# A change to a kernel

A Trainium2 kernel in Tile. Each change is traced through the code before it is run; then its result is given, and at the end why.

## The inputs

From the reference program:

~~~python
D_MODEL = 1024
BATCH = 1
SEQ = 2048
DEPTH = 1
CHUNK = 64
N_MIXERS = 2
N_RWKV = (DEPTH + N_MIXERS - 1) // N_MIXERS
N_GLA = DEPTH // N_MIXERS
D_FF = 4 * D_MODEL
NORM_EPS = 1e-5
RWKV_HEAD = 64
RWKV_HEADS = D_MODEL // RWKV_HEAD
N_SHIFT_MIX = 6
DECAY_LORA = max(32, int(round(1.8 * D_MODEL ** 0.5 / 32)) * 32)
A_LORA = max(32, int(round(1.8 * D_MODEL ** 0.5 / 32)) * 32)
GATE_LORA = max(32, int(round(0.6 * D_MODEL ** 0.8 / 32)) * 32)
GN_EPS = 1e-5 * RWKV_HEAD
GLA_HEADS = 4
GLA_QK = D_MODEL // 2
GLA_V = D_MODEL
GLA_DK = GLA_QK // GLA_HEADS
GLA_DV = GLA_V // GLA_HEADS
GLA_GATE_LORA = 16
GLA_GATE_NORMALIZER = 16.0
GLA_IN = 2 * GLA_QK + 2 * GLA_V + GLA_GATE_LORA
kernel_name = "rwkv7_gla_interleaved_hybrid"
_drawn_inputs = setup_inputs
def setup_inputs(seed: int = 0) -> dict:
    key = jax.random.key(seed)
    ks = jax.random.split(key, 32)
    f32 = jnp.float32
    def nrm(k, shape, scale):
        return jax.random.normal(k, shape, f32) * scale
    D = D_MODEL
    return {
        "x": nrm(ks[0], (BATCH, SEQ, D), 1.0),
        "norm_mix_g": 1.0 + nrm(ks[1], (DEPTH, D), 0.02),
        "norm_ffn_g": 1.0 + nrm(ks[2], (DEPTH, D), 0.02),
        "mlp_up": nrm(ks[3], (DEPTH, D, D_FF), D ** -0.5),
        "mlp_down": nrm(ks[4], (DEPTH, D_FF, D), D_FF ** -0.5),
        "rwkv_mu": jax.random.uniform(ks[5], (N_RWKV, N_SHIFT_MIX, D), f32),
        "rwkv_w_rkv": nrm(ks[6], (N_RWKV, 3, D, D), D ** -0.5),
        "rwkv_w0": nrm(ks[7], (N_RWKV, D), 1.0),
        "rwkv_w1": nrm(ks[8], (N_RWKV, D, DECAY_LORA), D ** -0.5),
        "rwkv_w2": nrm(ks[9], (N_RWKV, DECAY_LORA, D), 0.1 * DECAY_LORA ** -0.5),
        "rwkv_a0": nrm(ks[10], (N_RWKV, D), 0.1),
        "rwkv_a1": nrm(ks[11], (N_RWKV, D, A_LORA), D ** -0.5),
        "rwkv_a2": nrm(ks[12], (N_RWKV, A_LORA, D), 0.1 * A_LORA ** -0.5),
        "rwkv_g1": nrm(ks[13], (N_RWKV, D, GATE_LORA), D ** -0.5),
        "rwkv_g2": nrm(ks[14], (N_RWKV, GATE_LORA, D), GATE_LORA ** -0.5),
        "rwkv_k_k": 0.85 + nrm(ks[15], (N_RWKV, D), 0.02),
        "rwkv_k_a": 1.0 + nrm(ks[16], (N_RWKV, D), 0.02),
        "rwkv_r_k": nrm(ks[17], (N_RWKV, RWKV_HEADS, RWKV_HEAD), 0.1),
        "rwkv_lnx_w": 1.0 + nrm(ks[18], (N_RWKV, D), 0.02),
        "rwkv_lnx_b": nrm(ks[19], (N_RWKV, D), 0.02),
        "rwkv_w_o": nrm(ks[20], (N_RWKV, D, D), D ** -0.5),
        "gla_w_in": nrm(ks[21], (N_GLA, D, GLA_IN), D ** -0.5),
        "gla_w_gk2": nrm(ks[22], (N_GLA, GLA_GATE_LORA, GLA_QK), GLA_GATE_LORA ** -0.5),
        "gla_b_gk2": nrm(ks[23], (N_GLA, GLA_QK), 0.1),
        "gla_gnorm_g": 1.0 + nrm(ks[24], (N_GLA, GLA_DV), 0.02),
        "gla_w_o": nrm(ks[25], (N_GLA, GLA_V, D), GLA_V ** -0.5),
        "final_g": 1.0 + nrm(ks[26], (D,), 0.02),
    }
def setup_inputs(seed=0):
    import zlib
    import numpy as np
    out = dict(_drawn_inputs(seed))
    spreads = {}
    factors = {'norm_ffn_g': 9.527,
     'rwkv_w1': 8.0,
     'rwkv_w2': 8.0,
     'rwkv_k_k': 200.0,
     'rwkv_k_a': 5.045,
     'rwkv_lnx_w': 43.894,
     'rwkv_lnx_b': 40.767,
     'final_g': 22.292}
    for name, (base, spread) in spreads.items():
        noise = np.random.default_rng([zlib.crc32(name.encode()), seed]).standard_normal(out[name].shape)
        drawn = base * np.exp(spread * noise) if base else spread * noise
        out[name] = __import__('jax').numpy.asarray(drawn.astype(out[name].dtype))
    for name, factor in factors.items():
        out[name] = (out[name] * factor).astype(out[name].dtype)
    return out
~~~

## The kernel

This version passes the check below. Parts that the changes do not touch are left out, as marked.

~~~python
import math
from contextlib import ExitStack
import concourse.bass as bass
import concourse.tile as tile
from concourse import mybir
from concourse.masks import make_identity
from concourse._compat import with_exitstack
F32 = mybir.dt.float32
F32R = mybir.dt.float32r
AF = mybir.ActivationFunctionType
ALU = mybir.AluOpType
AX = mybir.AxisListType
PSUM = bass.MemoryType.PSUM
DRAM = bass.MemoryType.DRAM
P = 128
T = 2048
D = 1024
KT = D // P
FT = 4 * D // P
NH = 16
TB = 512
NB = T // TB
WIN = 128
NWB = TB // WIN
CH = 32
NC = WIN // CH
KAPPA = math.exp(-0.5)
SHIFT = KAPPA * WIN / 2
NORM_EPS = 1e-5
GN_EPS = 1e-5 * 64
(V_G, V_MR, V_MK, V_MV, V_MW, V_MA, V_MG, V_W0, V_A0, V_KK, V_KA, V_RK, V_FFN, V_FIN) = range(14)
@with_exitstack
def trunk(ctx: ExitStack, tc, xn, xt, vecs, lnw, lnb, wr, wk, wv, w1a1, w2, a2,
          g1m, g1t, g2m, g2t, wo, up, down, outT):
    nc = tc.nc
    const = ctx.enter_context(tc.tile_pool(name="const", bufs=1))
    dram = ctx.enter_context(tc.tile_pool(name="dram", bufs=1, space=DRAM))
    ident = const.tile([P, P], F32, tag="ident", name="ident")
    make_identity(nc, ident)
    id4 = const.tile([P, 32], F32, tag="id4", name="id4")
    for q in range(4):
        nc.gpsimd.tensor_copy(id4[32 * q:32 * q + 32], ident[32 * q:32 * q + 32, 32 * q:32 * q + 32])
    vec = const.tile([P, 14, KT], F32, tag="vec", name="vec")
    nc.sync.dma_start(vec, vecs)
    d_ar = [dram.tile([NWB, P, KT, NC, 64], F32, tag=f"d_ar{i}", name=f"d_ar{i}") for i in range(NB)]
    d_bk = [dram.tile([NWB, P, KT, NC, 64], F32, tag=f"d_bk{i}", name=f"d_bk{i}") for i in range(NB)]
    d_ec = [dram.tile([P, KT, NWB], F32, tag=f"d_ec{i}", name=f"d_ec{i}") for i in range(NB)]
    d_v = [dram.tile([TB, 2, 512], F32, tag=f"d_v{i}", name=f"d_v{i}") for i in range(NB)]
    d_bon = [dram.tile([P, NWB, 16], F32, tag=f"d_bon{i}", name=f"d_bon{i}") for i in range(NB)]
    d_g = [dram.tile([TB, 2, 512], F32, tag=f"d_g{i}", name=f"d_g{i}") for i in range(NB)]
    d_hn = [dram.tile([P, KT, TB + 1], F32, tag=f"d_hn{i}", name=f"d_hn{i}") for i in range(NB)]
    class Env:
        def __init__(self, sb, ps, **k):
            self.sb, self.ps = sb, ps
            self.__dict__.update(k)
    def wload(e, src, name, rows=P, cols=512, dup=False, tag="w", pool=None):
        bufs = e.wb if tag == "w" else 2
        raw = e.sb.tile([P, 512], F32, tag="wraw", name=f"{name}_w", bufs=e.wr)
        if dup:
            nc.sync.dma_start(raw[0:rows, 0:cols], src)
            nc.sync.dma_start(raw[rows:2 * rows, 0:cols], src)
            rows = 2 * rows
        else:
            nc.sync.dma_start(raw[0:rows, 0:cols], src)
        hi = (pool or e.sb).tile([P, 512], F32R, tag=tag + "h", name=f"{name}_wh", bufs=bufs)
        lo = (pool or e.sb).tile([P, 512], F32R, tag=tag + "l", name=f"{name}_wl", bufs=bufs)
        nc.scalar.copy(hi[0:rows, 0:cols], raw[0:rows, 0:cols])
        nc.vector.tensor_tensor(lo[0:rows, 0:cols], raw[0:rows, 0:cols], hi[0:rows, 0:cols], ALU.subtract)
        return hi, lo
    def mm3(out, lhs, rhs, first, last):
        nc.tensor.matmul(out, lhs[0], rhs[0], start=first, stop=False)
        nc.tensor.matmul(out, lhs[0], rhs[1], start=False, stop=False)
        nc.tensor.matmul(out, lhs[1], rhs[0], start=False, stop=last)
    def split(e, src, name):
        hi = e.sb.tile([P, TB], F32R, tag="sh", name=f"{name}h", bufs=e.xb)
        lo = e.sb.tile([P, TB], F32R, tag="sl", name=f"{name}l", bufs=e.xb)
        nc.scalar.copy(hi, src)
        nc.vector.tensor_tensor(lo, src, hi, ALU.subtract)
        return hi, lo
    ommu = const.tile([P, 6, KT], F32, tag="ommu", name="ommu")
    nc.vector.tensor_scalar(out=ommu, in0=vec[:, V_MR:V_MR + 6, :], scalar1=-1.0, scalar2=1.0, op0=ALU.mult, op1=ALU.add)
    def mixed(e, hk, vmu, name, parts=True):
        res = []
        for k in range(KT):
            h = hk(k)
            if parts:
                x32 = e.sb.tile([P, TB], F32, tag="t0", name=f"{name}_{k}", bufs=e.tb)
            elif e.xw:
                x32 = e.sb.tile([P, TB], F32, tag="x32", name=f"{name}_{k}", bufs=e.xw)
            else:
                if k == 0:
                    xall = e.sb.tile([P, KT, TB + 1], F32, tag="hn", name=f"{name}_all")
# ... lines 93 to 97 left out
    def wraw(e, src, name, cols=512):
        w = e.sb.tile([P, 512], F32, tag="wraw", name=name, bufs=e.wr)
        nc.sync.dma_start(w[:, 0:cols], src)
        return w
    def reload_hn(e, i, name):
        def hk(k):
            h = e.sb.tile([P, TB + 1], F32, tag="xs", name=f"{name}{i}_{k}", bufs=e.xs)
            nc.sync.dma_start(h, d_hn[i][:, k, :])
            return h
        return hk
    def v_proj(e, i, hk, parts=True):
        xs_ = mixed(e, hk, V_MV, f"xv{i}", parts)
        for par in range(2):
            pv = [e.ps.tile([P, 512], F32, tag="mm", name=f"pv{i}_{par}_{tt}", bufs=e.mm) for tt in range(NWB)]
# ... lines 112 to 120 left out
            for tt in range(NWB):
                vs = e.sb.tile([P, 512], F32, tag="vs", name=f"vs{i}_{par}_{tt}", bufs=2)
                nc.scalar.copy(vs, pv[tt])
                nc.gpsimd.dma_start(d_v[i][tt * P:tt * P + P, par, :], vs)
    def g_proj(e, i, hk):
        xs_ = mixed(e, hk, V_MG, f"xg{i}", False)
        pt = e.ps.tile([P, TB], F32, tag="mm", name=f"pt{i}", bufs=e.mm)
# ... lines 128 to 132 left out
        ts = e.sb.tile([P, TB], F32, tag="t0", name=f"ts{i}", bufs=e.tb)
        nc.scalar.copy(ts, pt)
        pg = e.ps.tile([P, TB], F32, tag="mm", name=f"pg{i}", bufs=e.mm)
# ... lines 136 to 140 left out
        pt = e.ps.tile([P, TB], F32, tag="mm", name=f"pu{i}", bufs=e.mm)
        nc.tensor.matmul(pt[0:32], id4, ts, start=True, stop=True)
        yield
        s32 = e.sb.tile([P, TB], F32, tag="t0", name=f"sg{i}", bufs=e.tb)
        nc.scalar.activation(s32, pg, AF.Sigmoid)
        G = split(e, s32, f"sg{i}")
        t32 = e.sb.tile([P, TB], F32, tag="t0", name=f"st{i}", bufs=e.tb)
        nc.scalar.activation(t32[0:32], pt[0:32], AF.Sigmoid)
        G3 = e.sb.tile([P, TB], F32R, tag="G3", name=f"G3{i}")
# ... lines 150 to 152 left out
        for par in range(2):
            w = wload(e, g2m[par], f"g2{i}_{par}")
            raw = e.sb.tile([P, 512], F32, tag="wraw", name=f"g2t{i}_{par}", bufs=e.wr)
            for q in range(3):
                nc.sync.dma_start(raw[32 * q:32 * q + 32], g2t[par])
            w3 = e.sb.tile([P, 512], F32R, tag="wh", name=f"g23{i}_{par}", bufs=e.wb)
            nc.scalar.copy(w3[0:96], raw[0:96])
            nc.vector.tensor_tensor(w3[64:96], raw[64:96], w3[64:96], ALU.subtract)
            for tt in range(NWB):
                c = slice(tt * P, tt * P + P)
                pm = e.ps.tile([P, 512], F32, tag="mm", name=f"pm{i}_{par}_{tt}", bufs=e.mm)
                mm3(pm, (G[0][:, c], G[1][:, c]), w, True, False)
                nc.tensor.matmul(pm, G3[0:96, c], w3[0:96], start=False, stop=True)
                gs = e.sb.tile([P, 512], F32, tag="vs", name=f"gs{i}_{par}_{tt}", bufs=2)
# ... lines 167 to 170 left out
    am = pm_.enter_context(tc.tile_pool(name="am", bufs=1, side="right"))
    psm = pm_.enter_context(tc.tile_pool(name="psm", bufs=1, space=PSUM, side="right"))
    ae = pe_.enter_context(tc.tile_pool(name="ae", bufs=1))
    pse = pe_.enter_context(tc.tile_pool(name="pse", bufs=1, space=PSUM))
    e = Env(am, psm, wb=3, wr=3, xb=10, tb=3, mm=4, xw=0, xs=2)
    hn = am.tile([P, KT, TB + 1], F32, tag="hn", name="hn")
    nc.gpsimd.memset(hn[:, :, 0:1], 0.0)
    kappa_b = ae.tile([P, 2], F32, tag="kappa_b", name="kappa_b")
    nc.gpsimd.memset(kappa_b[:, 0:1], SHIFT)
    nc.gpsimd.memset(kappa_b[:, 1:2], -SHIFT)
    half = ae.tile([P, 4, KT], F32, tag="half", name="half")
    for n, v in enumerate((V_KK, V_W0, V_A0, V_KA)):
        nc.vector.tensor_scalar_mul(half[:, n, :], vec[:, v, :], 0.5)
    omka = ae.tile([P, KT], F32, tag="omka", name="omka")
    nc.vector.tensor_scalar(out=omka, in0=half[:, 3, :], scalar1=-1.0, scalar2=1.0, op0=ALU.mult, op1=ALU.add)
    ones = ae.tile([P, WIN], F32, tag="ones", name="ones")
    nc.gpsimd.memset(ones, 1.0)
    selk = ae.tile([P, 2, 32], F32, tag="selk", name="selk")
    nc.gpsimd.memset(selk, 0.0)
    for h in range(2):
        for par in range(2):
            nc.gpsimd.memset(selk[64 * par:64 * par + 64, h, 2 * h + par:2 * h + par + 1], 1.0)
    selb = ae.tile([P, KT, P], F32R, tag="selb", name="selb")
    sel16 = ae.tile([P, 2, KT], F32, tag="sel16", name="sel16")
    selb32 = ae.tile([P, KT, 2, 64], F32, tag="ag", name="selb32")
    nc.gpsimd.memset(selb32, 0.0)
    for m in range(KT):
        for par in range(2):
# ... lines 199 to 205 left out
    cum = ae.tile([P, 4, NWB, WIN + 1], F32, tag="cum", name="cum")
# ... lines 207 to 209 left out
    def head(i):
        t0 = i * TB
        ss = am.tile([P, 2, NWB], F32, tag="ss", name=f"ss{i}")
        for tt in range(NWB):
            for hf in range(2):
                xs = am.tile([P, 512], F32, tag="xs", name=f"xs{i}_{tt}_{hf}", bufs=2)
                nc.sync.dma_start(xs, xn[t0 + tt * P:t0 + tt * P + P, hf * 512:hf * 512 + 512])
                nc.scalar.activation(xs, xs, AF.Square, accum_out=ss[:, hf, tt:tt + 1])
        rs = am.tile([P, NWB], F32, tag="rs", name=f"rs{i}")
# ... lines 219 to 222 left out
        psB = pse.tile([P, TB], F32, tag="bc", name=f"psB{i}", bufs=1)
# ... lines 224 to 228 left out
        for k in range(KT):
            xk = am.tile([P, TB], F32, tag="xs", name=f"xk{i}_{k}", bufs=2)
# ... lines 231 to 233 left out
    def lora(i):
        psL = psm.tile([P, TB], F32, tag="mm", name=f"psL{i}", bufs=e.mm)
        for hf in range(2):
            wl = am.tile([P, 512], F32, tag="wraw", name=f"wl{i}_{hf}", bufs=e.wr)
            nc.sync.dma_start(wl, w1a1[hf])
            ws = am.tile([P, 4, 2, 64], F32, tag="wsc", name=f"ws{i}_{hf}", bufs=1)
            wm = am.tile([P, 512], F32, tag="wsm", name=f"wm{i}_{hf}", bufs=1)
# ... lines 241 to 249 left out
        tw = am.tile([P, TB], F32, tag="t0", name=f"tw{i}", bufs=e.tb)
        TW = ae.tile([P, TB], F32R, tag="TW", name=f"TW{i}", bufs=2)
        TA = ae.tile([P, TB], F32R, tag="TA", name=f"TA{i}", bufs=2)
# ... lines 253 to 258 left out
    RB = 8
    KB = 10
    def r_proj(i, then):
        rr = rks[i][0]
        xs_ = mixed(e, lambda k: hn[:, k, :], V_MR, f"xr{i}")
        for m in range(KT):
            if m == AHEAD:
                then()
            pm = psm.tile([P, TB], F32, tag="mm", name=f"pr{i}_{m}", bufs=e.mm)
# ... lines 268 to 272 left out
            rr.append(ae.tile([P, TB], F32, tag="rr", name=f"rr{i}_{m}", bufs=RB))
            nc.scalar.copy(rr[m], pm)
            yield
    def k_proj(i):
        kr = []
        psN = pse.tile([P, TB], F32, tag="sumn", name=f"psN{i}", bufs=1)
        rks[i] = [[], kr, psN]
        xs_ = mixed(e, lambda k: hn[:, k, :], V_MK, f"xk{i}")
        for m in range(KT):
            pm = psm.tile([P, TB], F32, tag="mm", name=f"pk{i}_{m}", bufs=e.mm)
# ... lines 283 to 287 left out
            kr.append(ae.tile([P, TB], F32, tag="kr", name=f"kr{i}_{m}", bufs=KB))
            nc.scalar.copy(kr[m], pm)
            sq = ae.tile([P, TB], F32, tag="sq", name=f"sq{i}_{m}", bufs=2)
            nc.scalar.activation(sq, pm, AF.Square, scale=vec[:, V_KK, m:m + 1])
            j = m % 4
            nc.tensor.matmul(psN[32 * j:32 * j + 32], selk[:, m // 4, :], sq, start=(m < 4), stop=(m >= 4),
                             skip_group_check=True, tile_position=(0, 32 * j))
            yield
    def epilogue(i):
        rr, kr, psN = rks[i]
        TW, TA = tws[i]
        nn = ae.tile([P, TB], F32, tag="nn", name=f"nn{i}")
# ... lines 300 to 302 left out
        nh = ae.tile([P, TB], F32R, tag="nh", name=f"nh{i}")
        nl = ae.tile([P, TB], F32R, tag="nl", name=f"nl{i}")
        nc.scalar.copy(nh, nn)
        nc.vector.tensor_tensor(nl, nn, nh, ALU.subtract)
        yield
        ec = ae.tile([P, KT, NWB], F32, tag="ec", name=f"ec{i}")
        psO = pse.tile([P, TB], F32, tag="sumo", name=f"psO{i}", bufs=1)
        for hf in range(2):
            w2p = wload(e, w2[hf], f"w2{i}_{hf}", rows=64, dup=True, tag="w2", pool=ae)
            a2p = wload(e, a2[hf], f"a2{i}_{hf}", rows=64, dup=True, tag="w2", pool=ae)
            ag = ae.tile([P, 4, TB], F32, tag="ag", name=f"ag{i}_{hf}")
            for mm in range(4):
                m = hf * 4 + mm
                c = slice(mm * P, mm * P + P)
                pz = pse.tile([P, TB], F32, tag="ez", name=f"pz{i}_{m}", bufs=1)
                nc.tensor.matmul(pz, w2p[0][:, c], TW, start=True, stop=False)
                nc.tensor.matmul(pz, w2p[1][0:64, c], TW[0:64], start=False, stop=True)
                nc.scalar.activation(cum[:, mm, :, 1:WIN + 1], pz.rearrange("p (w t) -> p w t", w=NWB), AF.Tanh,
                                     scale=0.5, bias=half[:, 1, m:m + 1])
                for wd in range(NWB):
                    cv = cum[:, mm, wd, 1:WIN + 1]
                    nc.vector.tensor_tensor_scan(cv, ones, cv, 0.0, ALU.add, ALU.add)
                pq = pse.tile([P, TB], F32, tag="ez", name=f"pq{i}_{m}", bufs=1)
                nc.tensor.matmul(pq, a2p[0][:, c], TA, start=True, stop=False)
                nc.tensor.matmul(pq, a2p[1][64:128, c], TA[64:128], start=False, stop=True)
                nc.scalar.activation(ag[:, mm, :], pq, AF.Tanh, scale=0.5, bias=half[:, 2, m:m + 1])
            yield
            for mm in range(4):
                m = hf * 4 + mm
                ex = ae.tile([P, NWB, WIN + 1], F32, tag="ex", name=f"ex{i}_{m}")
                ei = ae.tile([P, NWB, WIN], F32, tag="ei", name=f"ei{i}_{m}")
                nc.scalar.activation(ex, cum[:, mm], AF.Exp, scale=-KAPPA / 2, bias=kappa_b[:, 0:1])
                nc.scalar.activation(ei, cum[:, mm, :, 1:WIN + 1], AF.Exp, scale=KAPPA / 2, bias=kappa_b[:, 1:2])
                nc.scalar.activation(ec[:, m, :], cum[:, mm, :, WIN], AF.Exp, scale=-KAPPA / 2)
                pn = pse.tile([P, TB], F32, tag="bc", name=f"pn{i}_{m}", bufs=1)
                nc.tensor.matmul(pn, selb[:, m, :], nh, start=True, stop=False)
                nc.tensor.matmul(pn, selb[:, m, :], nl, start=False, stop=True)
                kkn = ae.tile([P, TB], F32, tag="kkn", name=f"kkn{i}_{m}", bufs=1)
                nc.vector.scalar_tensor_tensor(kkn, kr[m], half[:, 0, m:m + 1], pn, ALU.mult, ALU.mult)
                ar = ae.tile([P, NWB, NC, 64], F32, tag="arbk", name=f"ar{i}_{m}", bufs=3)
                bk = ae.tile([P, NWB, NC, 64], F32, tag="arbk", name=f"bk{i}_{m}", bufs=3)
                def v4(t):
                    return t.rearrange("p (w c t) -> p w c t", w=NWB, c=NC)
# ... lines 346 to 349 left out
                nc.vector.tensor_mul(ar[:, :, :, CH:64], v4(rr[m]), exr)
                nc.vector.scalar_tensor_tensor(kkn, ag[:, mm, :], 1.0, kkn, ALU.add, ALU.mult)
                nc.vector.tensor_mul(bk[:, :, :, 0:CH], v4(kkn), eiv)
                km = ae.tile([P, TB], F32, tag="km", name=f"km{i}_{m}", bufs=2)
                nc.scalar.activation(km, ag[:, mm, :], AF.Identity, scale=half[:, 3, m:m + 1], bias=omka[:, m:m + 1])
                nc.vector.tensor_mul(km, km, kr[m])
                nc.vector.tensor_mul(bk[:, :, :, CH:64], v4(km), eiv)
                rk = ae.tile([P, TB], F32, tag="km", name=f"rk{i}_{m}", bufs=2)
# ... lines 358 to 362 left out
                nc.gpsimd.dma_start(d_bk[i][:, :, m].rearrange("w p c z -> p w (c z)"), bk.rearrange("p w c z -> p w (c z)"))
                yield
        nc.gpsimd.dma_start(d_ec[i], ec)
        so = ae.tile([P, TB], F32, tag="nn", name=f"so{i}")
        nc.scalar.copy(so, psO)
        pb = pse.tile([P, NWB, 16], F32, tag="bc", name=f"pb{i}", bufs=1)
        for tt in range(NWB):
            nc.tensor.matmul(pb[:, tt, :], so[:, tt * P:tt * P + P], sel16.rearrange("p a m -> p (a m)"),
                             start=(tt == 0), stop=True, skip_group_check=True)
        bon = ae.tile([P, NWB, 16], F32, tag="bon", name=f"bon{i}")
        nc.vector.tensor_copy(bon, pb)
        nc.gpsimd.dma_start(d_bon[i], bon)
        yield
    def run(g):
        for _ in g:
            pass
    def interleave(main, side, pattern):
        n = iter(pattern)
        for _ in main:
            for _ in range(next(n, 0)):
                next(side, None)
    def ahead(i):
        if i < NB:
            head(i)
            lora(i)
    AHEAD = 2
    PATR = (1, 1, 1, 1, 1, 1, 0, 0)
    PATK = (0, 1, 1, 1, 1, 1, 1, 0)
    PATV = (1, 1, 1, 1, 1, 1, 1, 1, 1, 1, 1, 1, 0, 0, 0, 0)
    def hn_of(k):
        return hn[:, k, :]
# ... lines 394 to 399 left out
    for i in range(NB - 1):
        side = epilogue(i)
        interleave(r_proj(i, lambda: ahead(i + 1)), side, PATR)
        interleave(k_proj(i + 1), side, PATK)
        run(side)
    side = epilogue(NB - 1)
    interleave(r_proj(NB - 1, lambda: None), side, PATR)
    interleave(v_proj(e, NB - 1, hn_of), side, PATV)
    run(side)
    run(g_proj(e, 0, reload_hn(e, 0, "g")))
    pe_.close()
    bq = ctx.enter_context(tc.tile_pool(name="bq", bufs=1))
    psb = ctx.enter_context(tc.tile_pool(name="psb", bufs=1, space=PSUM))
    lnwb = bq.tile([P, D], F32, tag="lnwb", name="lnwb")
    nc.sync.dma_start(lnwb, lnw.to_broadcast((P, D)))
    lnbb = bq.tile([P, D], F32, tag="lnbb", name="lnbb")
    nc.sync.dma_start(lnbb, lnb.to_broadcast((P, D)))
    mask = bq.tile([P, 64], F32, tag="mask", name="mask")
# ... lines 418 to 426 left out
    M = bq.tile([P, 32, 32], F32, tag="M", name="M")
    nc.gpsimd.memset(M, 0.0)
    NS = NC + 1
    suv = [[bq.tile([P, 8, 64], F32, tag=f"suv{a}{b}", name=f"suv{a}{b}") for b in range(2)] for a in range(NS)]
# ... lines 431 to 433 left out
    NLS = 2
    ls = [[bq.tile([P, 8, 64], F32, tag=f"ls{a}{b}", name=f"ls{a}{b}") for b in range(2)] for a in range(NLS)]
# ... lines 436 to 439 left out
    xbd = bq.tile([P, 4, NC, P], F32, tag="xbd", name="xbd")
    nc.gpsimd.memset(xbd, 0.0)
    zts = {}
    EARLY = 10
    class Win:
        pass
    def b_pre(w, r, bp, ps, cfg):
        i, wd = divmod(w, NWB)
        Le = bp.tile([P, 8, NC, 64], F32, tag="Le", name=f"Le{w}", bufs=cfg["l"])
        Lo = bp.tile([P, 8, NC, 64], F32, tag="Lo", name=f"Lo{w}", bufs=cfg["l"])
        bk = bp.tile([P, 8, NC, 64], F32, tag="Bk", name=f"Bk{w}", bufs=cfg["l"])
        ec = bp.tile([P, KT], F32, tag="ecw", name=f"ecw{w}", bufs=cfg["l"])
        bon = bp.tile([P, 16], F32, tag="bonw", name=f"bonw{w}", bufs=cfg["l"])
        nc.gpsimd.memset(Le[64:128], 0.0)
        nc.gpsimd.memset(Lo[0:64], 0.0)
        nc.sync.dma_start(Le[0:64], d_ar[i][wd, 0:64])
        nc.sync.dma_start(Lo[64:128], d_ar[i][wd, 64:128])
        nc.sync.dma_start(bk, d_bk[i][wd])
        nc.sync.dma_start(ec, d_ec[i][:, :, wd])
        nc.sync.dma_start(bon, d_bon[i][:, wd, :])
        sy = bp.tile([P, 8, NC, 32], F32, tag="sys", name=f"sy{w}")
        for c in range(NC):
            sc = ps.tile([P, 8, 64], F32, tag="pre", name=f"sc{w}_{c}", bufs=cfg["pre"])
            for p in range(8):
                nc.tensor.matmul(sc[64:128, p, :], bk[:, p, c, :], Le[:, p, c, :], start=(p == 0), stop=True, skip_group_check=True)
                nc.tensor.matmul(sc[0:64, p, :], bk[:, p, c, :], Lo[:, p, c, :], start=(p == 0), stop=True, skip_group_check=True)
            nc.scalar.copy(sy[0:96, :, c, :], sc[0:96, :, 0:32])
            nc.vector.tensor_tensor(Le[64:128, :, c, :], sc[64:128], mask[64:128].unsqueeze(1).to_broadcast((64, 8, 64)), ALU.mult)
            nc.vector.tensor_tensor(Lo[0:64, :, c, :], sc[0:64], mask[0:64].unsqueeze(1).to_broadcast((64, 8, 64)), ALU.mult)
            yield
        nc.vector.transpose(M[0:96], sy[0:96].rearrange("s p c t -> s t (p c)"))
        nc.gpsimd.affine_select(out=M[0:96], in_=M[0:96], compare_op=ALU.is_gt, fill=0.0, base=0,
                                pattern=[[1, 32], [-1, 32]], channel_multiplier=0)
        tmp = bp.tile([P, 256], F32, tag="tmp", name=f"tmp{w}")
        for s in range(1, 31):
            n = 31 - s
            tv = tmp[0:96, 0:n * s].rearrange("p (t c) -> p t c", c=s)
            nc.vector.tensor_tensor(tv, M[0:96, s + 1:32, s:s + 1].to_broadcast((96, n, s)), M[0:96, s:s + 1, 0:s].to_broadcast((96, n, s)), ALU.mult)
            nc.vector.tensor_tensor(M[0:96, s + 1:32, 0:s], M[0:96, s + 1:32, 0:s], tv, ALU.add)
            if s % 5 == 0:
                yield
        nc.gpsimd.memset(M[0:96].rearrange("p a b -> p (a b)")[:, 0:1024:33], 1.0)
        r.Le, r.Lo, r.bk, r.ec, r.bon = Le, Lo, bk, ec, bon
    def b_inv(w, bp):
        iv = bp.tile([P, 8, NC, 32], F32, tag="sys", name=f"iv{w}")
        nc.vector.transpose(iv[0:96].rearrange("s p c t -> s t (p c)"), M[0:96])
        for q in range(4):
            r = slice(32 * q, 32 * q + 32)
            src = slice(64 * (q // 2), 64 * (q // 2) + 32)
            hq = slice(4 * (q % 2), 4 * (q % 2) + 4)
            (nc.vector.tensor_copy if q % 2 else nc.scalar.copy)(xbd[r, :, :, r], iv[src, hq])
    def b_chain(w, r, bp, ps, cfg):
        i, wd = divmod(w, NWB)
        Le, Lo, bk, ec = r.Le, r.Lo, r.bk, r.ec
        for c in range(NC):
            n = w * NC + c
            S = suv[n % NS]
            Sn = suv[(n + 1) % NS]
            lsc = ls[n % NLS]
            r0 = wd * WIN + c * CH
            nc.sync.dma_start(S[0][96:128], d_v[i][r0:r0 + CH, 0, :].rearrange("t (p v) -> t p v", v=64))
            nc.sync.dma_start(S[1][32:64], d_v[i][r0:r0 + CH, 1, :].rearrange("t (p v) -> t p v", v=64))
            if c % 2 == 0:
                for hf in range(2):
                    pb = ps.tile([P, 4, P], F32, tag="pre", name=f"pb{w}_{c}_{hf}", bufs=cfg["pre"])
                    for k in range(4):
                        nc.tensor.transpose(pb[:, k, :], bk[:, hf * 4 + k, c:c + 2, :].rearrange("d c t -> d (c t)"), ident)
                    for e2 in range(2):
                        src = slice(64 * e2, 64 * e2 + 64)
                        dst = ls[(n + e2) % NLS]
                        nc.scalar.copy(dst[0][64:128, hf * 4:hf * 4 + 4], pb[src, :, 0:64])
                        nc.scalar.copy(dst[1][0:64, hf * 4:hf * 4 + 4], pb[src, :, 64:128])
            pw = ps.tile([P, 4, 64], F32, tag="chain", name=f"pw{w}_{c}", bufs=2)
            for k in range(4):
                for (L, Sx, q, p) in ((Lo, S[1], 0, k), (Lo, S[1], 1, 4 + k), (Le, S[0], 2, k), (Le, S[0], 3, 4 + k)):
                    nc.tensor.matmul(pw[32 * q:32 * q + 32, k, :], L[:, p, c, 0:32], Sx[:, p, :], start=(k == 0), stop=True,
                                     skip_group_check=True, tile_position=(0, 32 * q))
            ws = bp.tile([P, 4, 64], F32, tag="ws", name=f"ws{w}_{c}", bufs=2)
            nc.vector.tensor_copy(ws, pw)
            pu = ps.tile([P, 4, 64], F32, tag="chain", name=f"pu{w}_{c}", bufs=2)
            for k in range(4):
                nc.tensor.matmul(pu[:, k, :], xbd[:, k, c, :], ws[:, k, :], start=(k == 0), stop=True, skip_group_check=True)
            nc.vector.tensor_copy(S[0][64:96, 0:4], pu[64:96])
            nc.vector.tensor_copy(S[0][64:96, 4:8], pu[96:128])
            nc.scalar.copy(S[1][0:32, 0:4], pu[0:32])
            nc.scalar.copy(S[1][0:32, 4:8], pu[32:64])
            pS = ps.tile([P, 8, 64], F32, tag="chain", name=f"pS{w}_{c}", bufs=2)
            for p in range(8):
                nc.tensor.matmul(pS[0:64, p, :], lsc[0][:, p, :], S[0][:, p, :], start=(p == 0), stop=True, skip_group_check=True)
                nc.tensor.matmul(pS[64:128, p, :], lsc[1][:, p, :], S[1][:, p, :], start=(p == 0), stop=True, skip_group_check=True)
            for par in range(2):
                r = slice(64 * par, 64 * par + 64)
                if c == NC - 1:
                    nc.vector.tensor_tensor(Sn[par][r], pS[r], ec[r].unsqueeze(2).to_broadcast((64, 8, 64)), ALU.mult)
                else:
                    nc.scalar.copy(Sn[par][r], pS[r])
            yield
    def b_fin(w, r, bp, ps, cfg):
        i, wd = divmod(w, NWB)
        Le, Lo, bon = r.Le, r.Lo, r.bon
        if wd == 0:
            zts[i] = [(bp if i % 2 else zq).tile([P, 4, TB], F32, tag=f"zh{i % 2}{q}", name=f"zt{i}_{q}") for q in range(2)]
        zt = zts[i]
        for par, L in ((0, Le), (1, Lo)):
            y = ps.tile([P, 8, 64], F32, tag="y", name=f"y{w}_{par}", bufs=cfg["y"])
            for p in range(8):
                for c in range(NC):
                    nc.tensor.matmul(y[32 * c:32 * c + 32, p, :], L[:, p, c, 32:64], suv[(w * NC + c) % NS][par][:, p, :],
                                     start=(p == 0), stop=True, skip_group_check=True, tile_position=(0, 32 * c))
            vb = bp.tile([P, 8, 64], F32, tag="vb", name=f"vb{w}_{par}")
            gb = bp.tile([P, 8, 64], F32, tag="gb", name=f"gb{w}_{par}")
            nc.sync.dma_start(vb, d_v[i][wd * WIN:wd * WIN + WIN, par, :].rearrange("t (h v) -> t h v", v=64))
            nc.sync.dma_start(gb, d_g[i][wd * WIN:wd * WIN + WIN, par, :].rearrange("t (h v) -> t h v", v=64))
            cols = slice(par * 512, par * 512 + 512)
            nc.vector.tensor_tensor(vb, vb, bon[:, par * 8:par * 8 + 8].unsqueeze(2).to_broadcast((P, 8, 64)), ALU.mult)
            nc.vector.tensor_add(vb, vb, lnbb[:, cols].rearrange("p (h v) -> p h v", v=64))
            st = bp.tile([P, 2, 8], F32, tag="st", name=f"st{w}_{par}", bufs=2)
            nc.vector.tensor_reduce(st[:, 0, :], y, AX.X, ALU.add)
            nc.vector.tensor_scalar_mul(st[:, 0, :], st[:, 0, :], 1.0 / 64)
            yc = bp.tile([P, 8, 64], F32, tag="yc", name=f"yc{w}_{par}")
            nc.vector.tensor_tensor(yc, y, st[:, 0, :].unsqueeze(2).to_broadcast((P, 8, 64)), ALU.subtract)
            nc.scalar.activation(y, yc, AF.Square)
            nc.vector.tensor_reduce(st[:, 1, :], y, AX.X, ALU.add)
            nc.vector.tensor_scalar(out=st[:, 1, :], in0=st[:, 1, :], scalar1=1.0 / 64, scalar2=GN_EPS, op0=ALU.mult, op1=ALU.add)
            nc.vector.reciprocal(st[:, 1, :], st[:, 1, :])
            nc.scalar.sqrt(st[:, 1, :], st[:, 1, :])
            nc.vector.tensor_tensor(yc, yc, st[:, 1, :].unsqueeze(2).to_broadcast((P, 8, 64)), ALU.mult)
            nc.vector.tensor_mul(yc, yc, lnwb[:, cols].rearrange("p (h v) -> p h v", v=64))
            nc.vector.tensor_add(yc, yc, vb)
            nc.vector.tensor_mul(yc, yc, gb)
            pz = ps.tile([P, 4, P], F32, tag=cfg["ptag"], name=f"pz{w}_{par}", bufs=cfg["y"])
            ycf = yc.rearrange("p h v -> p (h v)")
            for k in range(4):
                nc.tensor.transpose(pz[:, k, :], ycf[:, k * P:k * P + P], ident)
            nc.scalar.copy(zt[par][:, :, wd * WIN:wd * WIN + WIN], pz)
            yield
    def stage_b(i, bp, ps, cfg):
        w0, w1 = i * NWB, (i + 1) * NWB
        r = Win()
        yield from b_pre(w0, r, bp, ps, cfg)
        b_inv(w0, bp)
        for w in range(w0, w1):
            nxt = Win()
            if w + 1 < w1 and cfg["l"] > 1:
                yield from b_pre(w + 1, nxt, bp, ps, cfg)
            yield from b_chain(w, r, bp, ps, cfg)
            if w + 1 < w1 and cfg["l"] > 1:
                b_inv(w + 1, bp)
            yield from b_fin(w, r, bp, ps, cfg)
            if w + 1 < w1 and cfg["l"] == 1:
                yield from b_pre(w + 1, nxt, bp, ps, cfg)
                b_inv(w + 1, bp)
            r = nxt
    p0 = ExitStack()
    b0 = p0.enter_context(tc.tile_pool(name="b0", bufs=1))
    side = stage_b(0, b0, psb, dict(l=2, pre=1, y=1, ptag="y"))
    for _ in range(EARLY):
        next(side)
    pm_.close()
    zq = ctx.enter_context(tc.tile_pool(name="zq", bufs=1, side="right"))
    with ExitStack() as pf:
        fp = pf.enter_context(tc.tile_pool(name="fp", bufs=1, side="right"))
        psf = pf.enter_context(tc.tile_pool(name="psf", bufs=1, space=PSUM, side="right"))
        FILL = (("v", 1), ("g", 1), ("v", 2), ("g", 2), ("g", 3))
        e = Env(fp, psf, wb=2, wr=6, xb=1, tb=2, mm=4, xw=16, xs=3)
        for f, i in FILL:
            for _ in (v_proj if f == "v" else g_proj)(e, i, reload_hn(e, i, f), *((False,) if f == "v" else ())):
                pass
        with tc.high_priority(100000):
            for _ in side:
                pass
    p0.close()
    bp = ctx.enter_context(tc.tile_pool(name="bp", bufs=1))
    cp = ctx.enter_context(tc.tile_pool(name="cp", bufs=1, side="right"))
    ps = ctx.enter_context(tc.tile_pool(name="cps", bufs=1, space=PSUM, side="right"))
    e = Env(cp, ps, wb=5, wr=3, xb=8)
    ones32 = cp.tile([P, 33], F32, tag="ones32", name="ones32")
    nc.vector.memset(ones32[:, 0:32], 1.0)
    nc.vector.memset(ones32[:, 32:33], 1.0 / 32.0)
    def norm(h, name):
        pss = ps.tile([P, TB], F32, tag="nrm", name=f"{name}s", bufs=1)
        for k in range(KT):
            sq = cp.tile([P, TB], F32, tag="t0", name=f"{name}q{k}", bufs=2)
            nc.scalar.activation(sq, h[k], AF.Square)
            j = k % 4
            nc.tensor.matmul(pss[32 * j:32 * j + 32], ones32[:, 0:32], sq, start=(k < 4), stop=(k >= 4),
                             skip_group_check=True, tile_position=(0, 32 * j))
        s = cp.tile([P, TB], F32, tag="t0", name=f"{name}c", bufs=2)
        nc.scalar.copy(s, pss)
        pt = ps.tile([P, NWB], F32, tag="nrm", name=f"{name}t", bufs=1)
        for tt in range(NWB):
            nc.tensor.matmul(pt[:, tt:tt + 1], s[:, tt * P:tt * P + P], ones32[:, 32:33], start=(tt == 0), stop=True, skip_group_check=True)
        rs = cp.tile([P, NWB], F32, tag="rs", name=f"{name}r", bufs=2)
        nc.vector.tensor_scalar(out=rs, in0=pt, scalar1=1.0 / D, scalar2=NORM_EPS, op0=ALU.mult, op1=ALU.add)
        nc.vector.reciprocal(rs, rs)
        nc.scalar.sqrt(rs, rs)
        pb = ps.tile([P, TB], F32, tag="nrm", name=f"{name}b", bufs=1)
        for tt in range(NWB):
            nc.tensor.matmul(pb[:, tt * P:tt * P + P], rs[:, tt:tt + 1].to_broadcast((P, P)), ident,
                             start=(tt == 0), stop=True, skip_group_check=True)
        rb = cp.tile([P, TB], F32, tag="rb", name=f"{name}B")
        nc.scalar.copy(rb, pb)
        return rb
    FG = 4
    UB = 5
    def c_out(i):
        t0 = i * TB
        zt = zts[i]
        zs = [split(e, zt[k // 4][:, k % 4, :], f"z{i}_{k}") for k in range(KT)]
        hh = [(bp if i % 2 else zq).tile([P, 4, TB], F32, tag=f"zh{i % 2}{q}", name=f"h{i}_{q}") for q in range(2)]
        h = hs[i] = [hh[m // 4][:, m % 4, :] for m in range(KT)]
        for m in range(KT):
            po = ps.tile([P, TB], F32, tag="mm", name=f"po{i}_{m}", bufs=3)
            for hf in range(2):
                w = wload(e, wo[m, hf], f"o{i}_{m}_{hf}")
                for kk in range(4):
                    k = hf * 4 + kk
                    mm3(po, (w[0][:, kk * P:kk * P + P], w[1][:, kk * P:kk * P + P]), zs[k], k == 0, k == KT - 1)
            nc.sync.dma_start(h[m], xt[m, :, t0:t0 + TB])
            nc.vector.tensor_add(h[m], po, h[m])
            yield
    def c_norm(i):
        h = hs[i]
        rb = norm(h, f"n{i}")
        ns = nss[i] = []
        for k in range(KT):
            n32 = cp.tile([P, TB], F32, tag="t0", name=f"hn{i}_{k}", bufs=2)
            nc.vector.scalar_tensor_tensor(n32, h[k], vec[:, V_FFN, k:k + 1], rb, ALU.mult, ALU.mult)
            ns.append(split(e, n32, f"hn{i}_{k}"))
    def c_up(i, f):
        ns = nss[i]
        pu = ps.tile([P, TB], F32, tag="mm", name=f"pu{i}_{f}", bufs=3)
        for hf in range(2):
            w = wload(e, up[f, hf], f"u{i}_{f}_{hf}")
            for kk in range(4):
                k = hf * 4 + kk
                mm3(pu, (w[0][:, kk * P:kk * P + P], w[1][:, kk * P:kk * P + P]), ns[k], k == 0, k == KT - 1)
        rl = cp.tile([P, TB], F32, tag="rl", name=f"rl{i}_{f}", bufs=2)
        nc.scalar.activation(rl, pu, AF.Relu)
        nc.scalar.activation(rl, rl, AF.Square)
        uh = cp.tile([P, TB], F32R, tag="uh", name=f"uh{i}_{f}", bufs=UB)
        ul = cp.tile([P, TB], F32R, tag="ul", name=f"ul{i}_{f}", bufs=UB)
        nc.scalar.copy(uh, rl)
        nc.vector.tensor_tensor(ul, rl, uh, ALU.subtract)
        return uh, ul
    def c_down(i, g, mh, us):
        h = hs[i]
        ws_ = [wload(e, down[g * FG + f, mh], f"d{i}_{g}_{f}_{mh}") for f in range(FG)]
        for mm in range(4):
            m = mh * 4 + mm
            pd = ps.tile([P, TB], F32, tag="mm", name=f"pd{i}_{g}_{m}", bufs=3)
            for f in range(FG):
                mm3(pd, (ws_[f][0][:, mm * P:mm * P + P], ws_[f][1][:, mm * P:mm * P + P]), us[f], f == 0, f == FG - 1)
            nc.vector.tensor_add(h[m], h[m], pd)
    def c_final(i):
        h = hs[i]
        rb = norm(h, f"f{i}")
        for k in range(KT):
            o = cp.tile([P, TB], F32, tag="t0", name=f"o{i}_{k}", bufs=2)
            nc.vector.scalar_tensor_tensor(o, h[k], vec[:, V_FIN, k:k + 1], rb, ALU.mult, ALU.mult)
            nc.gpsimd.dma_start(outT[k, :, i * TB:i * TB + TB], o)
    hs, nss = {}, {}
    def phase_c():
        yield from c_out(0)
        c_norm(0)
        for i in range(NB):
            us = []
            for f in range(FG):
                us.append(c_up(i, f))
                yield
            for g in range(FT // FG):
                last = g + 1 == FT // FG
                nxt = [] if last else [c_up(i, g * FG + FG)]
                c_down(i, g, 0, us)
                yield
                if last and i + 1 < NB:
                    yield "complete"
                    yield from c_out(i + 1)
                    c_norm(i + 1)
                    yield i + 2
                c_down(i, g, 1, us)
                yield
                us = nxt
                if not last:
                    for f in range(1, FG):
                        us.append(c_up(i, g * FG + FG + f))
                        yield
            c_final(i)
    cfg = dict(l=1, pre=1, y=1, ptag="y")
    SPREAD = 1.6
    side = stage_b(1, bp, psb, cfg)
    acc = 0.0
    for step in phase_c():
        if step == "complete":
            for _ in side:
                pass
        elif step and step < NB:
            side = stage_b(step, bp, psb, cfg)
        acc += SPREAD
        while acc >= 1.0:
            acc -= 1.0
            next(side, None)
def _layout(inp):
    import numpy as np
    def c(a):
        return np.ascontiguousarray(a)
# ... lines 746 to 752 left out
    def lhs(w):
        w = np.asarray(w)
        k, m = w.shape
        return c(w.reshape(2, k // 256, P, m // P, P).transpose(3, 0, 2, 1, 4).reshape(m // P, 2, P, k // 2))
# ... lines 757 to 760 left out
    return {
# ... lines 762 to 765 left out
        "lnb": c(np.asarray(inp["rwkv_lnx_b"])[0][eo].reshape(1, D)),
        "wr": lhs(wrkv[0]),
        "wk": lhs(wrkv[1]),
        "wv": c(wrkv[2][:, eo].reshape(KT, P, 2, 512).transpose(2, 0, 1, 3)),
# ... lines 770 to 780 left out
def kernel(**inputs):
    import numpy as np
    import concourse.bacc as bacc
    from concourse.bass_utils import run_bass_kernel_spmd
    nc = bacc.Bacc("TRN2", target_bir_lowering=False, num_devices=1)
    arrays, args = {}, []
    for name, a in _layout(inputs).items():
        arrays[f"in_{name}"] = a
        args.append(nc.dram_tensor(f"in_{name}", a.shape, mybir.dt.from_np(a.dtype), kind="ExternalInput").ap())
    args.append(nc.dram_tensor("out_0", (KT, P, T), F32, kind="ExternalOutput").ap())
# ... lines 791 to 796 left out
~~~

## The check

Each version is built for the chip and then run in the instruction-level simulator with its race detector on. The run must end, and the outputs must be finite and agree with the reference within bounds. A version can fail by a data race, a semaphore race, a deadlock, NaN or inf, wrong values, a read of memory that it has not written, or a refusal by the build. The simulator fills memory that was never written with NaN and refuses most reads of bytes that still belong to an earlier tile. Tile gives a tile its slot at its first write; tiles of one tag take their slots in the order in which the code first writes them, while other ready work may be reordered; a deadlock over slots is found when the kernel is built.

## Change 1, to the kernel above

~~~diff
--- before.py
+++ after.py
@@ -449,7 +449,7 @@
         Lo = bp.tile([P, 8, NC, 64], F32, tag="Lo", name=f"Lo{w}", bufs=cfg["l"])
         bk = bp.tile([P, 8, NC, 64], F32, tag="Bk", name=f"Bk{w}", bufs=cfg["l"])
         ec = bp.tile([P, KT], F32, tag="ecw", name=f"ecw{w}", bufs=cfg["l"])
-        bon = bp.tile([P, 16], F32, tag="bonw", name=f"bonw{w}", bufs=cfg["l"])
+        bon = bp.tile([P, 16], F32, tag="bonw", name=f"bonw{w}", bufs=2)
         nc.gpsimd.memset(Le[64:128], 0.0)
         nc.gpsimd.memset(Lo[0:64], 0.0)
         nc.sync.dma_start(Le[0:64], d_ar[i][wd, 0:64])
@@ -534,18 +534,22 @@
                 else:
                     nc.scalar.copy(Sn[par][r], pS[r])
             yield
-    def b_fin(w, r, bp, ps, cfg):
-        i, wd = divmod(w, NWB)
-        Le, Lo, bon = r.Le, r.Lo, r.bon
-        if wd == 0:
-            zts[i] = [(bp if i % 2 else zq).tile([P, 4, TB], F32, tag=f"zh{i % 2}{q}", name=f"zt{i}_{q}") for q in range(2)]
-        zt = zts[i]
-        for par, L in ((0, Le), (1, Lo)):
-            y = ps.tile([P, 8, 64], F32, tag="y", name=f"y{w}_{par}", bufs=cfg["y"])
+    def b_y(w, r):
+        r.y = []
+        for par, L in ((0, r.Le), (1, r.Lo)):
+            y = (psy if par else psb).tile([P, 8, 64], F32, tag="y", name=f"y{w}_{par}")
             for p in range(8):
                 for c in range(NC):
                     nc.tensor.matmul(y[32 * c:32 * c + 32, p, :], L[:, p, c, 32:64], suv[(w * NC + c) % NS][par][:, p, :],
                                      start=(p == 0), stop=True, skip_group_check=True, tile_position=(0, 32 * c))
+            r.y.append(y)
+    def b_fin(w, r, bp, ps, cfg):
+        i, wd = divmod(w, NWB)
+        bon = r.bon
+        if wd == 0:
+            zts[i] = [(bp if i % 2 else zq).tile([P, 4, TB], F32, tag=f"zh{i % 2}{q}", name=f"zt{i}_{q}") for q in range(2)]
+        zt = zts[i]
+        for par, y in enumerate(r.y):
             vb = bp.tile([P, 8, 64], F32, tag="vb", name=f"vb{w}_{par}")
             gb = bp.tile([P, 8, 64], F32, tag="gb", name=f"gb{w}_{par}")
             nc.sync.dma_start(vb, d_v[i][wd * WIN:wd * WIN + WIN, par, :].rearrange("t (h v) -> t h v", v=64))
@@ -567,7 +571,7 @@
             nc.vector.tensor_mul(yc, yc, lnwb[:, cols].rearrange("p (h v) -> p h v", v=64))
             nc.vector.tensor_add(yc, yc, vb)
             nc.vector.tensor_mul(yc, yc, gb)
-            pz = ps.tile([P, 4, P], F32, tag=cfg["ptag"], name=f"pz{w}_{par}", bufs=cfg["y"])
+            pz = (psy if par else psb).tile([P, 4, P], F32, tag="y", name=f"pz{w}_{par}")
             ycf = yc.rearrange("p h v -> p (h v)")
             for k in range(4):
                 nc.tensor.transpose(pz[:, k, :], ycf[:, k * P:k * P + P], ident)
@@ -575,33 +579,32 @@
             yield
     def stage_b(i, bp, ps, cfg):
         w0, w1 = i * NWB, (i + 1) * NWB
-        r = Win()
+        r, last = Win(), None
         yield from b_pre(w0, r, bp, ps, cfg)
         b_inv(w0, bp)
         for w in range(w0, w1):
-            nxt = Win()
-            if w + 1 < w1 and cfg["l"] > 1:
-                yield from b_pre(w + 1, nxt, bp, ps, cfg)
             yield from b_chain(w, r, bp, ps, cfg)
-            if w + 1 < w1 and cfg["l"] > 1:
+            if last:
+                yield from b_fin(w - 1, last, bp, ps, cfg)
+            b_y(w, r)
+            last, r = r, Win()
+            if w + 1 < w1:
+                yield from b_pre(w + 1, r, bp, ps, cfg)
                 b_inv(w + 1, bp)
-            yield from b_fin(w, r, bp, ps, cfg)
-            if w + 1 < w1 and cfg["l"] == 1:
-                yield from b_pre(w + 1, nxt, bp, ps, cfg)
-                b_inv(w + 1, bp)
-            r = nxt
+        yield from b_fin(w1 - 1, last, bp, ps, cfg)
     p0 = ExitStack()
     b0 = p0.enter_context(tc.tile_pool(name="b0", bufs=1))
-    side = stage_b(0, b0, psb, dict(l=2, pre=1, y=1, ptag="y"))
+    side = stage_b(0, b0, psb, dict(l=2, pre=1))
     for _ in range(EARLY):
         next(side)
     pm_.close()
     zq = ctx.enter_context(tc.tile_pool(name="zq", bufs=1, side="right"))
+    psy = ctx.enter_context(tc.tile_pool(name="psy", bufs=1, space=PSUM, side="right"))
     with ExitStack() as pf:
         fp = pf.enter_context(tc.tile_pool(name="fp", bufs=1, side="right"))
         psf = pf.enter_context(tc.tile_pool(name="psf", bufs=1, space=PSUM, side="right"))
         FILL = (("v", 1), ("g", 1), ("v", 2), ("g", 2), ("g", 3))
-        e = Env(fp, psf, wb=2, wr=6, xb=1, tb=2, mm=4, xw=16, xs=3)
+        e = Env(fp, psf, wb=2, wr=6, xb=1, tb=2, mm=3, xw=16, xs=3)
         for f, i in FILL:
             for _ in (v_proj if f == "v" else g_proj)(e, i, reload_hn(e, i, f), *((False,) if f == "v" else ())):
                 pass
@@ -617,7 +620,7 @@
     nc.vector.memset(ones32[:, 0:32], 1.0)
     nc.vector.memset(ones32[:, 32:33], 1.0 / 32.0)
     def norm(h, name):
-        pss = ps.tile([P, TB], F32, tag="nrm", name=f"{name}s", bufs=1)
+        pss = psb.tile([P, TB], F32, tag="y", name=f"{name}s")
         for k in range(KT):
             sq = cp.tile([P, TB], F32, tag="t0", name=f"{name}q{k}", bufs=2)
             nc.scalar.activation(sq, h[k], AF.Square)
@@ -626,14 +629,14 @@
                              skip_group_check=True, tile_position=(0, 32 * j))
         s = cp.tile([P, TB], F32, tag="t0", name=f"{name}c", bufs=2)
         nc.scalar.copy(s, pss)
-        pt = ps.tile([P, NWB], F32, tag="nrm", name=f"{name}t", bufs=1)
+        pt = psb.tile([P, NWB], F32, tag="y", name=f"{name}t")
         for tt in range(NWB):
             nc.tensor.matmul(pt[:, tt:tt + 1], s[:, tt * P:tt * P + P], ones32[:, 32:33], start=(tt == 0), stop=True, skip_group_check=True)
         rs = cp.tile([P, NWB], F32, tag="rs", name=f"{name}r", bufs=2)
         nc.vector.tensor_scalar(out=rs, in0=pt, scalar1=1.0 / D, scalar2=NORM_EPS, op0=ALU.mult, op1=ALU.add)
         nc.vector.reciprocal(rs, rs)
         nc.scalar.sqrt(rs, rs)
-        pb = ps.tile([P, TB], F32, tag="nrm", name=f"{name}b", bufs=1)
+        pb = psb.tile([P, TB], F32, tag="y", name=f"{name}b")
         for tt in range(NWB):
             nc.tensor.matmul(pb[:, tt * P:tt * P + P], rs[:, tt:tt + 1].to_broadcast((P, P)), ident,
                              start=(tt == 0), stop=True, skip_group_check=True)
@@ -725,7 +728,7 @@
                         us.append(c_up(i, g * FG + FG + f))
                         yield
             c_final(i)
-    cfg = dict(l=1, pre=1, y=1, ptag="y")
+    cfg = dict(l=1, pre=1)
     SPREAD = 1.6
     side = stage_b(1, bp, psb, cfg)
     acc = 0.0
~~~

### Trace

1. The diff, in order.
   - `b_pre`: tag `bonw` becomes `bufs=2`.
   - `b_y` is new: it holds the y matmuls, with par 0 in `psb` tag "y" and par 1 in `psy` tag "y".
   - `b_fin` reads `r.y`, and `pz` goes to the same two tags.
   - `stage_b` is reordered: chain(w), fin(w-1), y(w), pre(w+1), inv(w+1), with one fin at the end.
   - cfg loses `y` and `ptag`.
   - `psy` is a new right-side PSUM pool of one bank.
   - The `Env` of the fill phase goes from `mm=4` to `mm=3`.
   - `norm` takes its three PSUM tiles from `psb` tag "y" instead of `ps` tag "nrm".

2. `bonw`. Order of accesses: pre(w+1) writes bon(w+1), fin(w) reads bon(w), pre(w+2) writes bon(w+2). Two are live at once and two slots exist. The growth is 64 bytes per partition, too small to need a space sum.

3. Names. `psy` is assigned after the `next(side)` loop with `EARLY = 10`. Does that loop reach `b_y`? `b_pre` yields 4 times in `for c in range(NC)` and 6 times at s = 5, 10, 15, 20, 25, 30. Ten calls stop at the tenth yield, inside `b_pre`, so the first use of `psy` follows its assignment.

4. `suv` lifetime. y(w) reads slots (4w+c)%5 for c = 0..3. For w=0 these are 0..3, and chain(0) has also written slot 4. For w=1 they are 4, 0, 1, 2, with 3 as the new state. Only fin(w-1), which does not touch `suv`, lies between chain(w) and y(w); chain(w+1), the next overwriter, is written after y(w), so Tile's write-after-read tracking orders it.

5. `Le`, `Lo`, `bk`, `ecw` with `l=1`. pre(w+1) first writes them after chain(w) and y(w), which are their last readers, since `b_fin` now needs only `bon` and `y`. `M` is rewritten after inv(w) has read it, and `xbd` by inv(w+1) after chain(w). One slot each suffices.

6. Tag "y" within a stage: y(w), pz(w), y(w+1), pz(w+1), in each pool. pz(w) waits for the second `tensor_reduce` of y(w), which needs nothing from pz. y(w+1) waits for the `nc.scalar.copy` of pz(w), already traced in fin(w). That closes.

7. `norm` in the same `psb` tag: can it be traced while a y is live, with its reader later?
   - c_norm(0): `c_out(0)` yields 8 times, 8 × 1.6 = 12.8, so 12 calls of `next(side)`. `b_y` runs on call 15 (10 from pre, 4 from chain, then resume). No y is live.
   - c_norm(1..3): `"complete"` drains the side first.
   - c_final(0) and c_final(1): the new stage starts at `yield i + 2`, and only two consumer steps precede c_final, so at most 4 calls, still in `b_pre`.
   - c_final(2) and c_final(3): the side is exhausted.
   All norms therefore find the tag free or waiting only on earlier readers.

8. `zts`. zt(2) shares `zh0` with h(0), and its first write is now later than before, in fin(8), after c_final(0) has been traced. zt(3) stands likewise to h(1). `c_out(i+1)` runs after the drain, which includes the final `b_fin(w1 - 1, ...)`. Every window is finished.

9. PSUM banks. The Trainium skill's PSUM page gives 8 banks of 2 KiB. `psb` holds pre 1 + chain 2 + y 1 = 4. Fill phase: 4 + psy 1 + psf 3 = 8. Phase C: 4 + psy 1 + mm 3 = 8. The space fits, and `mm=3` is the price paid in the fill.

10. Do the users of `psf` "mm" work with three slots? `g_proj` shows `pt`, `pg`, `pu`, at most three together, then `pm` one at a time. Its left-out lines are not needed for that count. `v_proj` makes `pv = [e.ps.tile([P, 512], F32, tag="mm", ...) for tt in range(NWB)]`: four tiles of one tag, with `NWB = TB // WIN = 4`. They are copied out only in the later `for tt` loop, after all accumulation. `FILL` calls `v_proj` for i = 1 and 2 with this `Env`.

11. Is the accumulation loop k-outer, so that all four are open at once? Lines 112 to 120 are left out. The printed evidence is `PATV`, sixteen entries matched to `v_proj`'s yields. Two values of `par` give eight per par, which equals KT = 8, the contraction tiles, not NWB = 4. `wv` is laid out as (2, KT, P, 512), one 512-column weight tile per (par, k), which serves all four `tt`. Allocating four accumulators before the loop fits this nest. A tt-outer nest would finish one tile before the next and need no four at once; the printed counts speak against it.

12. Running it for par 0, k=0: pv[0], pv[1], pv[2] take the three slots at their first matmuls. pv[3] needs a fourth, free only after `nc.scalar.copy(vs, pv[0])`, which needs pv[0]'s k=7 matmul. Can ready work be reordered to reach k=7 first? The k=0 weight tile and x split stay held for pv[3]'s k=0 matmul. `wb=2` allows weights k=1, but k=2 needs the k=0 slot. With `xb=1`, a split per k stops already at k=1. So pv[0] never reaches k=7, its copy never runs, pv[3] gets no slot: a cycle. Earlier calls of `v_proj` use the first `Env` with `mm=4`, so the fill is the first place.

13. Weighing. The window reorder, `psy`, the shared norm bank and `bonw` all close. The fault is `mm=3` under four simultaneous accumulators in `v_proj`. It does not depend on timing, and a cycle over slots is found at the build. The remaining doubt lies in the unseen loop nest. The forecast is a deadlock on tag "mm" in the fill phase.

Verdict before the run: it deadlocks (chance of passing: 8 in 100).

### Result

The version deadlocked.

~~~text
DeadlockException: Deadlock detected!
Tile pv1_0_3_6263 (needed by I-6269, InstMatmult from kernel.py::119) is waiting for a slot of tag 'mm' of pool 'psf' (bufs=3); all of that tag's slots are held by pv1_0_0_6260, pv1_0_1_6261, pv1_0_2_6262.
Tile v1_0_6_6300 (needed by I-6301, InstDMACopy from kernel.py::100) is waiting for a slot of tag 'wraw' of pool 'fp' (bufs=6); all of that tag's slots are held by v1_0_0_6264, v1_0_1_6270, v1_0_2_6276, v1_0_3_6282, v1_0_4_6288, v1_0_5_6294.
Tile xv2_0_6560 (needed by I-6561, InstActivation from kernel.py::94) is waiting for a slot of tag 'x32' of pool 'fp' (bufs=16); all of that tag's slots are held by xg1_0_6390, xg1_1_6395, xg1_2_6400, xg1_3_6405, xg1_4_6410, xg1_5_6415, xg1_6_6420, xg1_7_6425, xv1_0_6222, xv1_1_6227, xv1_2_6232, xv1_3_6237, xv1_4_6242, xv1_5_6247, xv1_6_6252, xv1_7_6257.
Tile v2_3_6573 (needed by I-6574, InstDMACopy from kernel.py::105) is waiting for a slot of tag 'xs' of pool 'fp' (bufs=3); all of that tag's slots are held by v2_0_6558, v2_1_6563, v2_2_6568.
Tile h0_0_9011 (needed by I-9050, InstDMACopy from kernel.py::661) is waiting for a slot of tag 'zh00' of pool 'zq' (bufs=1); all of that tag's slots are held by zt0_0_7766.
Tile h0_1_9012 (needed by I-9322, InstDMACopy from kernel.py::661) is waiting for a slot of tag 'zh01' of pool 'zq' (bufs=1); all of that tag's slots are held by zt0_1_7767.
Tile Le5_9965 (needed by I-9970, InstMemset from kernel.py::453) is waiting for a slot of tag 'Le' of pool 'bp' (bufs=1); all of that tag's slots are held by Le4_9052.
Tile Lo5_9966 (needed by I-9971, InstMemset from kernel.py::454) is waiting for a slot of tag 'Lo' of pool 'bp' (bufs=1); all of that tag's slots are held by Lo4_9053.
Tile Bk5_9967 (needed by I-9974, InstDMACopy from kernel.py::457) is waiting for a slot of tag 'Bk' of pool 'bp' (bufs=1); all of that tag's slots are held by Bk4_9054.
[cut]
~~~

## Why change 1 failed

Another version passed the same check. Against the failing version (the hunks that bear on the fault; 7 others are left out):

~~~diff
--- before.py
+++ after.py
@@ -440,7 +440,8 @@
     xbd = bq.tile([P, 4, NC, P], F32, tag="xbd", name="xbd")
     nc.gpsimd.memset(xbd, 0.0)
     zts = {}
-    EARLY = 10
+    EARLY = 1
+    CB = 1
     class Win:
         pass
     def b_pre(w, r, bp, ps, cfg):
@@ -509,21 +510,21 @@
                         dst = ls[(n + e2) % NLS]
                         nc.scalar.copy(dst[0][64:128, hf * 4:hf * 4 + 4], pb[src, :, 0:64])
                         nc.scalar.copy(dst[1][0:64, hf * 4:hf * 4 + 4], pb[src, :, 64:128])
-            pw = ps.tile([P, 4, 64], F32, tag="chain", name=f"pw{w}_{c}", bufs=2)
+            pw = ps.tile([P, 4, 64], F32, tag="chain", name=f"pw{w}_{c}", bufs=CB)
             for k in range(4):
                 for (L, Sx, q, p) in ((Lo, S[1], 0, k), (Lo, S[1], 1, 4 + k), (Le, S[0], 2, k), (Le, S[0], 3, 4 + k)):
                     nc.tensor.matmul(pw[32 * q:32 * q + 32, k, :], L[:, p, c, 0:32], Sx[:, p, :], start=(k == 0), stop=True,
                                      skip_group_check=True, tile_position=(0, 32 * q))
             ws = bp.tile([P, 4, 64], F32, tag="ws", name=f"ws{w}_{c}", bufs=2)
             nc.vector.tensor_copy(ws, pw)
-            pu = ps.tile([P, 4, 64], F32, tag="chain", name=f"pu{w}_{c}", bufs=2)
+            pu = ps.tile([P, 4, 64], F32, tag="chain", name=f"pu{w}_{c}", bufs=CB)
             for k in range(4):
                 nc.tensor.matmul(pu[:, k, :], xbd[:, k, c, :], ws[:, k, :], start=(k == 0), stop=True, skip_group_check=True)
             nc.vector.tensor_copy(S[0][64:96, 0:4], pu[64:96])
             nc.vector.tensor_copy(S[0][64:96, 4:8], pu[96:128])
             nc.scalar.copy(S[1][0:32, 0:4], pu[0:32])
             nc.scalar.copy(S[1][0:32, 4:8], pu[32:64])
-            pS = ps.tile([P, 8, 64], F32, tag="chain", name=f"pS{w}_{c}", bufs=2)
+            pS = ps.tile([P, 8, 64], F32, tag="chain", name=f"pS{w}_{c}", bufs=CB)
             for p in range(8):
                 nc.tensor.matmul(pS[0:64, p, :], lsc[0][:, p, :], S[0][:, p, :], start=(p == 0), stop=True, skip_group_check=True)
                 nc.tensor.matmul(pS[64:128, p, :], lsc[1][:, p, :], S[1][:, p, :], start=(p == 0), stop=True, skip_group_check=True)
@@ -534,10 +535,10 @@
                 else:
                     nc.scalar.copy(Sn[par][r], pS[r])
             yield
-    def b_y(w, r):
+    def b_y(w, r, ps):
         r.y = []
         for par, L in ((0, r.Le), (1, r.Lo)):
-            y = (psy if par else psb).tile([P, 8, 64], F32, tag="y", name=f"y{w}_{par}")
+            y = ps.tile([P, 8, 64], F32, tag=f"y{par}", name=f"y{w}_{par}")
             for p in range(8):
                 for c in range(NC):
                     nc.tensor.matmul(y[32 * c:32 * c + 32, p, :], L[:, p, c, 32:64], suv[(w * NC + c) % NS][par][:, p, :],
@@ -571,7 +572,7 @@
             nc.vector.tensor_mul(yc, yc, lnwb[:, cols].rearrange("p (h v) -> p h v", v=64))
             nc.vector.tensor_add(yc, yc, vb)
             nc.vector.tensor_mul(yc, yc, gb)
-            pz = (psy if par else psb).tile([P, 4, P], F32, tag="y", name=f"pz{w}_{par}")
+            pz = ps.tile([P, 4, P], F32, tag=f"y{par}", name=f"pz{w}_{par}")
             ycf = yc.rearrange("p h v -> p (h v)")
             for k in range(4):
                 nc.tensor.transpose(pz[:, k, :], ycf[:, k * P:k * P + P], ident)
@@ -599,12 +600,11 @@
         next(side)
     pm_.close()
     zq = ctx.enter_context(tc.tile_pool(name="zq", bufs=1, side="right"))
-    psy = ctx.enter_context(tc.tile_pool(name="psy", bufs=1, space=PSUM, side="right"))
     with ExitStack() as pf:
         fp = pf.enter_context(tc.tile_pool(name="fp", bufs=1, side="right"))
         psf = pf.enter_context(tc.tile_pool(name="psf", bufs=1, space=PSUM, side="right"))
         FILL = (("v", 1), ("g", 1), ("v", 2), ("g", 2), ("g", 3))
-        e = Env(fp, psf, wb=2, wr=6, xb=1, tb=2, mm=3, xw=16, xs=3)
+        e = Env(fp, psf, wb=2, wr=6, xb=1, tb=2, mm=4, xw=16, xs=3)
         for f, i in FILL:
             for _ in (v_proj if f == "v" else g_proj)(e, i, reload_hn(e, i, f), *((False,) if f == "v" else ())):
                 pass
~~~

The build stops on a cycle of tile slots in `v_proj`'s first fill call. `pv = [... for tt in range(NWB)]` makes four tiles of tag "mm", copied out only after the accumulation. The change cut the fill's `Env` to `mm=3` to give `psy` its bank.

The message names the first link: `pv1_0_3` waits while `pv1_0_0` to `pv1_0_2` hold all three slots. With `parts` False, x sits in "x32" and the weights in "wraw". Each weight tile serves all four accumulators, so `v1_0_0` to `v1_0_5` stay held for `pv1_0_3`'s matmuls. `v1_0_6` cannot load, the first accumulators never finish, and no "mm" slot is freed. The loop's own lines are left out, but this agrees with the held tiles listed. The `zq` and `bp` waits are likely consequences.

The deciding rule comes from the code and the message: four accumulators open together need four slots when the operand tiles held for the fourth keep the first three from finishing. In the passing kernel `mm=4` protected the same lines.

Restoring `mm=4` is the cure. Dropping `psy` makes room, and the second y bank moves into `psb`, paid for by `CB = 1`: pre 1 + chain 1 + y0 1 + y1 1 = 4, with psf 4, is 8 banks.

On a chip. The build stops while the instructions are being ordered, so no program exists and nothing reaches a chip.

The trace in hindsight. Steps 10 and 11 decided it: four `pv` tiles on three slots, k outermost. Step 11 inferred the nest of the left-out lines from printed counts; the message's held weight tiles bear it out. Step 12 reaches the right cycle, but two of its limits are false for this call, which passes `parts` False. "`wb=2` allows weights k=1, but k=2 needs the k=0 slot": the weights take "wraw" with `wr=6`, so k=0 to 5 load and k=6 blocks. "With `xb=1`, a split per k stops already at k=1": no split limits x here; all eight `xv1` tiles sit in "x32", `xw=16`. The separate `b_y` is kept in the version that passed; what it does with the window order, the norm tiles and `bonw` is not printed.

To carry over. When a change takes a PSUM bank by lowering the buffer count of a tag, count for every user of that tag the accumulators open together before the first is copied out. Then follow which operand slots the unplaced accumulator keeps held.
